# A change to a kernel

A Trainium2 kernel in raw Bass. Each change is traced through the code before it is run; then its result is given, and at the end why.

## The inputs

From the reference program:

~~~python
D_MODEL = 1024
BATCH = 1
SEQ = 512
DEPTH = 1
HEAD_DIM = 128
N_HEADS = D_MODEL // HEAD_DIM
GDN_HEADS = N_HEADS // 2
NSA_HEADS = N_HEADS - GDN_HEADS
GDN_WIDTH = GDN_HEADS * HEAD_DIM
NSA_WIDTH = NSA_HEADS * HEAD_DIM
GDN_CONV = 4
GDN_CHUNK = 64
CMP_BLOCK = 32
CMP_STRIDE = 16
SEL_BLOCK = 64
N_SELECT = 16
WINDOW = 512
Q_BLOCK = 128
D_FF = 2816
FFN_CONV = 3
N_GATES = 3
IN_SPLITS = (GDN_WIDTH, GDN_WIDTH, GDN_WIDTH, GDN_WIDTH, GDN_HEADS, GDN_HEADS,
             NSA_WIDTH, HEAD_DIM, HEAD_DIM, HEAD_DIM, HEAD_DIM, HEAD_DIM, HEAD_DIM,
             N_GATES * NSA_HEADS)
N_IN = 4 * GDN_WIDTH + 2 * GDN_HEADS + NSA_WIDTH + 6 * HEAD_DIM + N_GATES * NSA_HEADS
EPS = 1e-6
NEG_INF = -1e30
FORCE_BONUS = 1e4
CHUNK = 64
N_META = 16
META_PAD = (CHUNK - N_META % CHUNK) % CHUNK
RMS_EPS = 1e-6
GLA_HEADS = 4
GLA_DK = D_MODEL // 8
GLA_DV = D_MODEL // 4
GLA_GATE_RANK = 16
GLA_GATE_NORM = 16.0
GLA_QK = GLA_HEADS * GLA_DK
GLA_VW = GLA_HEADS * GLA_DV
def setup_inputs(seed=0):
    out = dict(first_inputs(seed))
    for name, value in second_inputs(seed + 1).items():
        if name != "x":
            out[name + "_2"] = value
    return out
def setup_inputs(seed=0):
    import zlib
    import numpy as np
    out = dict(_drawn_inputs(seed))
    spreads = {}
    factors = {'norm1_w': 4.274,
     'gdn_out_norm_w': 5.154,
     'nsa_q_norm_w': 8.0,
     'nsa_k_norm_cmp': 29.367,
     'nsa_k_norm_slc': 8.0,
     'nsa_k_norm_win': 8.0,
     'cmp_k_pos': 8.0,
     'cmp_v_pos': 61.259,
     'norm2_w': 3.692,
     'ffn_conv_b': 3.82,
     'gla_b_gate_2': 2.83,
     'gla_norm_w_2': 98.561,
     'ssd_d_2': 200.0,
     'ssd_norm_w_2': 182.304,
     'ln_final_w_2': 22.825,
     'ln_mix_w_2': 3.583,
     'ssd_conv_b_2': 32.753,
     'ln_ffn_w_2': 64.0}
    for name, (base, spread) in spreads.items():
        noise = np.random.default_rng([zlib.crc32(name.encode()), seed]).standard_normal(out[name].shape)
        drawn = base * np.exp(spread * noise) if base else spread * noise
        out[name] = __import__('jax').numpy.asarray(drawn.astype(out[name].dtype))
    for name, factor in factors.items():
        out[name] = (out[name] * factor).astype(out[name].dtype)
    return out
~~~

## The kernel

This version passes the check below. Parts that the changes do not touch are left out, as marked.

~~~python
import concourse.bass as bass
from concourse import mybir
from contextlib import ExitStack
F32 = mybir.dt.float32
R32 = mybir.dt.float32r
U32 = mybir.dt.uint32
B16 = mybir.dt.bfloat16
ALU = mybir.AluOpType
ACT = mybir.ActivationFunctionType
AX = mybir.AxisListType
M, A_, S_ = ALU.mult, ALU.add, ALU.subtract
NEG = -1e30
EPS = 1e-6
class Mark:
    def __init__(self, name, sem, base):
        self.name, self.sem, self.base = name, sem, base
class Line:
    def __init__(self, e):
        self.e, self.met, self.sent, self.end = e, {}, {}, None
    def wait_ge(self, mark, v):
        v += mark.base
        if v > self.met.get(mark.sem.name, 0):
            self.e.wait_ge(mark.sem, v)
            self.met[mark.sem.name] = v
    def then_inc(self, ins, mark):
        ins.then_inc(mark.sem, 1)
        self.sent[mark.name] = self.sent.get(mark.name, 0) + 1
        self.end = (mark, self.sent[mark.name])
    def settle(self):
        self.wait_ge(*self.end)
CHAINS = [
    [("ada_w", 2), ("w1", 24), ("at_s", 48), ("kV_mm", 3), ("ff", 68), ("qk_mm", 12), ("glo_mm", 2), ("vt_mm", 16),
     ("gk_t", 4), ("up_mm", 8), ("dt_mm", 1), ("x_mm", 48), ("gb_mm", 8), ("usk", 12), ("us", 8), ("w2", 8),
     ("wq_mm", 16), ("u_t", 128), ("v_mm", 63), ("vd", 8)],
    [("ada", 22), ("G_mm", 5), ("vm_mm", 4), ("gkd_mm", 4), ("t_mm", 16), ("ijw_mm", 3)],
    [("cmp_h", 4), ("tm_mm", 5), ("g0_mm", 26), ("co_mm", 4), ("gS0_mm", 4), ("dt_c", 2), ("dt_e", 1), ("z_mm", 32),
     ("ab_mm", 96)],
    [("u_mm", 15), ("at_t", 48), ("go_mm", 4), ("gat_mm", 4), ("tM_mm", 4)],
    [("u_all", 15), ("g1_mm", 26), ("wS_mm", 3), ("ga_mm", 16), ("tB_mm", 4)],
    [("me_mm", 1), ("cmp2", 2), ("dc_mm", 2), ("g2_mm", 26), ("go_all", 4), ("gS_mm", 16), ("tBm_mm", 4)],
    [("at_pv", 16), ("go_mm2", 8), ("ss_mm", 32)],
    [("g3_mm", 26), ("gsq_mm", 4), ("cb_mm", 4)],
    [("gall", 4), ("sg_mm", 16)],
    [("scv", 1), ("st_sq", 40)],
    [("hi", 32), ("sco", 16), ("ge_u", 128)],
    [("sc_end", 9), ("wex", 4), ("ph", 64)],
    [("cvs", 12), ("dc_a", 4), ("at_ex", 48), ("c_o", 4), ("fs", 22), ("qk_a", 4), ("vt", 16), ("ga", 16), ("pj_x",
     48), ("gbs", 8), ("mh", 8), ("stg", 96)],
    [("hid", 2), ("me_a", 2), ("g0_sc", 5), ("go_sq", 4), ("fhi", 22), ("gln", 2), ("ge", 8), ("oh", 8), ("dt_x",
     3), ("pj_z", 32)],
    [("me_sq", 1), ("u_sq", 15), ("at_pt", 48), ("go_rt", 4), ("ge_x", 4), ("cv2s", 24)],
    [("u_sr", 5), ("g1_sc", 5), ("go_hi", 4), ("gk_x", 4), ("pj_t", 16)],
    [("w1a", 10), ("g0_ex", 1), ("g2_sc", 5), ("go_c", 8), ("pj_tM", 4)],
# ... lines 54 to 60 stand in the diff
    [("h", 32), ("wsel", 4)],
    [("ve_end", 9), ("ijw", 3)],
    [("w1v", 2), ("blk", 2), ("u_rc", 5), ("at_mx", 48), ("state", 3), ("go_lo", 4), ("fg", 22), ("gcum", 1),
     ("gkn", 4), ("ol", 8), ("cv2", 24), ("ml", 8), ("ab", 96)],
    [("cv", 12), ("tm", 5), ("at_p", 48), ("c_vn", 3), ("flo", 22), ("ge_d", 4), ("dt_av", 1), ("xe", 32)],
    [("u_fin", 15), ("at_lo", 16), ("go_m", 4), ("rd", 16), ("gk_d", 4), ("ss", 32)],
    [("me_v", 2), ("kc", 2), ("me_h", 1), ("g0_dv", 21), ("ge_n", 4), ("pj_cb", 4)],
    [("dc_v", 3), ("g1_dv", 21), ("gk_c", 4), ("xd", 32)],
    [("g2_dv", 21), ("gkd", 4), ("yi", 16)],
    [("g3_dv", 21), ("gS0", 4), ("yp", 16)],
    [("g2_rd", 1), ("g3_rd", 1), ("gat", 4), ("yv", 16)],
    [("gS", 28), ("mrc", 4)],
    [("grc", 4), ("dgd", 4)],
    [("grs", 4), ("yl", 16)],
]
class Sems:
    def __init__(self, nc, ctx):
        self.made = {}
        for row in CHAINS:
            sem, base = ctx.enter_context(nc.semaphore(row[0][0])), 0
            for name, n in row:
                self.made[name] = Mark(name, sem, base)
                base += n
        self.nc, self.ctx = nc, ctx
    def __call__(self, name):
        if name not in self.made:
            self.made[name] = Mark(name, self.ctx.enter_context(self.nc.semaphore(name)), 0)
        return self.made[name]
def weave(*gens):
    gens = [[g, n, 0.0] for g, n in gens]
    while gens:
        for x in list(gens):
            x[2] += x[1]
            while x[2] >= 1:
                x[2] -= 1
                if next(x[0], 0) == 0:
                    gens.remove(x)
                    break
                yield
def together(*gens):
    for _ in weave(*gens):
        pass
def in_turn(*gens):
    alive = list(gens)
    while alive:
        for x in list(alive):
            if next(x, 0) == 0:
                alive.remove(x)
            yield
def ts(e, out, a, s1, op0, s2=None, op1=None):
    if op1 is None:
        return e.tensor_scalar(out, a, s1, None, op0)
    return e.tensor_scalar(out, a, s1, s2, op0, op1)
def stt(e, out, a, x, b, op0, op1):
    return e.scalar_tensor_tensor(out=out, in0=a, scalar=x, in1=b, op0=op0, op1=op1)
def bc(ap, n):
    a = ap.unsqueeze(2)
    return a.to_broadcast([a.shape[0], a.shape[1], n])
def rep(ap, n):
    a = ap.unsqueeze(1)
    return a.to_broadcast([a.shape[0], n, a.shape[2]])
def flat(ap):
    return ap.rearrange("p a b -> p (a b)")
def quad(ap):
    return ap.rearrange("p (a b) -> p a b", a=4)
CONST = {}
GT = 128
ND = 512 - GT
def const_array():
    import numpy as np
    CONST.clear()
    p = np.arange(128)[:, None]
    i = np.arange(128)[None, :]
    ch = (p // 64) == (i // 64)
    parts = [("ident", p == i), ("ones", np.ones((128, 128))), ("upper", p <= i),
             ("cum64", ch & (p <= i)), ("same64", ch)]
    for l in range(7):
        s = 1 << l
# ... lines 139 to 151 left out
    for name, a in parts:
        CONST[name] = (off, a.shape[1])
        off += a.shape[1]
    return np.concatenate([a.astype(np.float32) for _, a in parts], axis=1)
# ... lines 156 to 213 left out
def _build(nc, D, ctx):
    s = Sems(nc, ctx)
    def sb(name, shape, dt=F32, c=ctx):
        return c.enter_context(nc.sbuf_tensor(name, shape, dt))
    cst = sb("cst", [128, D["consts"].shape[1]])
    C = {k: cst[:, o:o + n] for k, (o, n) in CONST.items()}
    cols = sb("cols", [128, D["cols"].shape[1]])
# ... lines 221 to 250 left out
    def norm_bufs(i, c):
        return ([sb(f"nt{j}_{i}", [128, 512], F32, c) for j in range(2)],
                [sb(f"nq{j}_{i}", [128, 512], F32, c) for j in range(3)],
# ... lines 254 to 259 left out
    with ExitStack() as ar:
# ... lines 261 to 281 left out
        with ExitStack() as a2:
# ... lines 283 to 286 left out
            PC = sb("PC", [32, 128], F32, a2)
# ... lines 288 to 303 left out
    with ExitStack() as ar:
        oT = sb("oT", [128, 8, 512], F32, ar)
        qk = sb("qk", [128, 8, 512], F32, ar)
        with ExitStack() as am:
# ... lines 308 to 312 left out
            msk = sb("msk", [128, 1024], U32, am)
# ... lines 314 to 316 left out
            ggs = [sb(f"ggs{j}", [128, 512], F32, am) for j in range(2)]
            km = sb("km", [128, 4, 16], F32, am)
            Gm = sb("Gm", [128, 4, 16], F32, am)
            kdm = sb("kdm", [128, 16], F32, am)
            kdmt = sb("kdmt", [16, 128], F32, am)
            glg = [sb(f"glg{j}", [128, 8], F32, am) for j in range(2)]
            glr = sb("glr", [128, 4], F32, am)
        with ExitStack() as a2:
            oh = sb("oh", [128, 8, 512], R32, a2)
            ol = sb("ol", [128, 8, 512], R32, a2)
            og = sb("og", [128, 8, 512], F32, a2)
    lt, ltm = flat(oT[:, 0:4, :]), oT[:, 4, 0:64]
    g2w = oT[0:16, 5, :]
    glo = flat(oT[:, 6:8, :])[0:16, 0:528]
    ya = qk
    with ExitStack() as ar:
        def a_set(j, c):
            return {n_: sb(f"{n_}{j}", shp, F32, c) for n_, shp in
                    (("xsg", [128, 4, 512]), ("CTm", [128, 2, 512]), ("Bt", [128, 4, 128]), ("cb", [128, 4, 128]),
                     ("yz", [128, 4, 512]))}
        with ExitStack() as a2:
            sets = [a_set(0, a2)]
            yst = [sb(f"yst{j}", [128, 2, 512], R32, a2) for j in range(2)]
            sets.append(a_set(1, a2))
            dtt = sb("dtt", [128, 5, 32], F32, a2)
            av = sb("av", [128, 5, 32], F32, a2)
            ac = sb("ac", [128, 5, 32], F32, a2)
            nac = sb("nac", [128, 4, 32], F32, a2)
            te = sb("te", [128, 9, 32], F32, a2)
            eal = sb("eal", [128, 8, 32], F32, a2)
            eac = sb("eac", [128, 4, 32], F32, a2)
            Bm = sb("Bm", [16, 128], F32, a2)
            cm = sb("cm", [128, 5, 16], F32, a2)
            ms = sb("ms", [128, 48], F32, a2)
            SS = [sb(f"SS{j}", [128, 512], F32, a2) for j in range(2)]
            xd = sb("xd", [128, 512], F32, a2)
            xe = [sb(f"xe{j}", [128, 512], F32, a2) for j in range(2)]
            sg = sb("sgm", [128, 8, 128], F32, a2)
            zt = sb("zt", [128, 512], F32, a2)
            yt = sb("yt", [128, 512], F32, a2)
            dg = sb("dg", [128, 4, 128], F32, a2)
            raw = [sb(f"raw{j}", [128, 532], F32, a2) for j in range(2)]
            cvo = [sb(f"cvo{j}", [128, 528], F32, a2) for j in range(2)]
            BTg = sb("BTg", [128, 528], F32, a2)
            CTg = sb("CTg", [128, 528], F32, a2)
        gsb = sb("gsb", [128, 8, 512], F32, ar)
        with ExitStack() as a2:
            y23 = [sb(f"y23_{j}", [128, 2, 512], R32, a2) for j in range(2)]
        x2 = sb("x2", [128, 8, 512], F32, ar)
        ysl = [sb(f"ysl{j}", [128, 2, 512], R32, ar) for j in range(3)]
        ya2 = sb("ya2", [128, 8, 512], F32, ar)
        mt = [sb(f"mt{j}", [128, 512], F32, ar) for j in range(3)]
        nb[3] = norm_bufs(3, ar)
        sb("up_to_raw", [128, 1532], F32, ar)
        ysl = [sb(f"ysl{j}", [128, 2, 512], R32, ar) for j in range(3, 6)] + ysl
    dtx, al2, xsm = xd[:, 0:160], flat(sg[:, :, :])[:, 0:256], flat(dg[:, :, :])[0:16, :]
    with ExitStack() as ar:
        sb("choice_lists", [128, 8192], F32, ar)
        pqT = sb("pqT", [128, 16, 512], F32, ar)
        sall = sb("sall", [128, 4, 16, 128], F32, ar)
    IN_SALL = {0: 0, 1: 1, 2: 3, 3: 2}
    gsel = sb("gsel", [128, 2, 128], U32)
    with ExitStack() as ar:
        s_ = sb("s_", [128, 16, 128], F32, ar)
        sr = sb("sr", [128, 256], F32, ar)
        top = sb("top", [128, 16, 16], F32, ar)
        tix = sb("tix", [128, 16, 16], U32, ar)
        sel = sb("sel", [128, 3, 128], F32, ar)
        red8 = sb("red8", [128, 2, 8], F32, ar)
        tops = [top, cols[:, 0:256].rearrange("p (n k) -> p n k", n=16), top, top]
        tixs = [tix, cst[:, 256:512].bitcast(U32).rearrange("p (n k) -> p n k", n=16), tix, tix]
        Ah = [sb(f"Ah{j}", [128, 4, 128], F32, ar) for j in range(2)]
        Bh = [sb(f"Bh{j}", [128, 4, 128], F32, ar) for j in range(2)]
        ub = [sb(f"ub{j}", [128, 1024], F32, ar) for j in range(2)]
        stage = [sb(f"stage{j}", [128, 128, 64], F32, ar) for j in range(2)]
        gst = [sb(f"gst{j}", [128, ND], F32, ar) for j in range(2)]
        dot = sb("dot", [128, 128], F32, ar)
    by_h8 = lambda ap: ap.rearrange("p (h k) -> p h k", h=8)
# ... lines 395 to 401 stand in the diff
    eq = flat(s_[:, 0:8, :]).bitcast(B16).rearrange("p (a n) -> p a n", a=16)
    place = cst[:, CONST["lvl0"][0]:CONST["lvl0"][0] + 1024].bitcast(B16).rearrange("p (a n) -> p a n", a=16)
    with ExitStack() as ar:
        gv = [sb(f"gv{j}", [128, 2, ND], F32, ar) for j in range(3)]
        wv = [sb(f"wv{j}", [128, 6, 2, 64], F32, ar) for j in range(3)]
        sb("past_choice", [128, 656], F32, ar)
        sb("ub_kept", [128, 2048], F32, ar)
        ph = [sb(f"ph{j}", [128, 2, ND], R32, ar) for j in range(2)]
        pl = [sb(f"pl{j}", [128, 2, ND], R32, ar) for j in range(2)]
        with ExitStack() as a2:
            ub += [sb(f"ub{j}", [128, 1024], F32, a2) for j in range(2, 6)]
        ub += [flat(s_[:, 8 * j:8 * j + 8, :]) for j in range(2)]
        x3 = sb("x3", [128, 8, 512], F32, ar)
        acc = sb("acc", [128, 1024], F32, ar)
        gwt = sb("gwt", [128, 128], F32, ar)
        fin = sb("fin", [128, 8, 512], F32, ar)
        sb("past_rows", [128, 2048], F32, ar)
        nb[4] = norm_bufs(4, ar)
    plan = _plan()
    SLOT = {(n, i): k for k, (n, i, _, _) in enumerate(plan)}
    PART = {}
    for k, e in enumerate(plan):
        if e[3]:
            PART[k] = len(PART)
    WHOLE = {q: k for k, q in PART.items()}
    freed, used = {}, {}
    def load(y, k):
        name, i, n, parts = plan[k]
        if k >= 4:
            if k - 4 in PART:
                y.wait_ge(s("parts"), PART[k - 4] + 1)
            else:
                y.wait_ge(*freed[k - 4])
        y.e.dma_start(ring[k % 4][:, 0:n], D[name][i][:, 0:n]).then_inc(s(f"ring{k % 4}").sem, 16)
    def loads(y, name, lo, hi):
        for i in range(lo, hi):
            load(y, SLOT[name, i] + 4)
    def high(a, q):
        k = WHOLE[q]
        n = plan[k][2]
        a.wait_ge(s(f"ring{k % 4}"), 16 * (k // 4 + 1))
        if q >= 2:
            a.wait_ge(*used[q - 2])
        a.then_inc(a.e.activation(wh[q % 2][:, 0:n], ring[k % 4][:, 0:n], ACT.Copy), s("whi"))
    def low(v, q):
        k = WHOLE[q]
        n = plan[k][2]
        v.wait_ge(s("whi"), q + 1)
        v.then_inc(v.e.tensor_tensor(wl[q % 2][:, 0:n], ring[k % 4][:, 0:n], wh[q % 2][:, 0:n].bitcast(F32), S_),
                   s("parts"))
    def next_high(a, name, i):
        if PART[SLOT[name, i]] + 2 < len(PART):
            high(a, PART[SLOT[name, i]] + 2)
    def next_low(v, name, i):
        if PART[SLOT[name, i]] + 2 < len(PART):
            low(v, PART[SLOT[name, i]] + 2)
    def take(p, name, i):
        k = SLOT[name, i]
        if k in PART:
            p.wait_ge(s("parts"), PART[k] + 1)
            return wh[PART[k] % 2], wl[PART[k] % 2]
        p.wait_ge(s(f"ring{k % 4}"), 16 * (k // 4 + 1))
        return ring[k % 4]
    def gone(name, i, sem, v):
        k = SLOT[name, i]
        if k in PART:
            used[PART[k]] = (sem, v)
        else:
            freed[k] = (sem, v)
    def end_sc(a):
        a.then_inc(a.e.activation(dots[:, 0:1], C["ones"][:, 0:1], ACT.Copy), s("sc_end"))
    def end_ve(v):
        v.then_inc(v.e.memset(dots[:, 1:2], 0.0), s("ve_end"))
    def arrive(line, k):
        line.wait_ge(s("sc_end"), k)
        line.wait_ge(s("ve_end"), k)
    def mm(p, out, pairs, start=True, stop=True, check=True):
        for i, (l, r) in enumerate(pairs):
            ins = p.e.matmul(out, l, r, start=start and i == 0, stop=stop and i == len(pairs) - 1,
                             skip_group_check=not check)
        return ins
    def mm3(p, out, pairs, start=True, stop=True, check=True):
        each = []
        for (ah, al), (bh, bl) in pairs:
            each += [(ah, bh), (ah, bl), (al, bh)]
        return mm(p, out, each, start, stop, check)
    def tr(p, out, in_):
        k = in_.shape[0]
# ... lines 490 to 523 left out
    def run(g):
        for _ in g:
# ... lines 526 to 531 left out
    def on_all_rows(p, out, r):
        for j in range(4):
            ins = p.e.matmul(out[:, 128 * j:128 * j + 128], r[:, j:j + 1].to_broadcast([128, 128]), ident, start=j == 0,
# ... lines 535 to 603 left out
    def norm_ve(v, i, src, wcol, shift=None, out=None):
# ... lines 605 to 614 left out
        for k in range(8):
            if out is not None:
                v.then_inc(stt(v.e, out[:, k, :], src[:, k, :], wcol[:, k:k + 1], bank[6][:, :], M, M), s("fin"))
# ... lines 618 to 707 left out
    def units_pe(p, x):
# ... lines 709 to 711 left out
        for j in range(lo, hi):
            T, c = unit[j][0].shape[1], 4 * (j - lo)
# ... lines 714 to 719 left out
    def units_all(p, x):
        lo, hi = UNITS[x]
        p.wait_ge(s("u_sr"), x + 1)
        for j in range(lo, hi):
            T, c = unit[j][0].shape[1], 4 * (j - lo)
# ... lines 725 to 728 left out
            else:
                ins = p.e.matmul(bank[4 + j % 3][:, 0:T], ur[0:T, c:c + 1].to_broadcast([T, 128]), ident[0:T, 0:T],
                                 start=True, stop=True)
            p.then_inc(ins, s("u_all"))
    def units_square(a, x):
        for j in range(*UNITS[x]):
# ... lines 735 to 737 left out
            a.then_inc(a.e.activation(rs[j % 4][:, 0:src.shape[1]], src, ACT.Square), s("u_sq"))
    def units_at(x):
        lo, hi = UNITS[x]
        T = unit[lo][0].shape[1]
        return (slice(0, 128), slice(0, 4 * (hi - lo)), unit[lo][1]) if T == 512 else (slice(0, T), slice(0, 1), unit[lo][1])
    def units_root(a, x):
        r, c, _ = units_at(x)
# ... lines 745 to 754 left out
    def units_scale(v, x):
        for j in range(*UNITS[x]):
            src, _, fac = unit[j]
            v.wait_ge(s("u_all"), j + 1)
            v.then_inc(stt(v.e, src, src, fac, bank[4 + j % 3][:, 0:src.shape[1]], M, M), s("u_fin"))
# ... lines 760 to 784 left out
        v.then_inc(v.e.tensor_tensor(blk[:, 0:16, :], src[:, :, 0:31], bc(pos[:, 0:16], 31), A_), s("ve"))
# ... lines 786 to 861 left out
    def win1_pe(p):
        for n in dense(p, "win1", 0, 24, 2, 8, hk, h_ready(0), lambda n: bank[n % 3][:, :],
# ... lines 864 to 877 left out
            for x, at in enumerate((8, 12, 17, 19, 22)):
                if n == at:
# ... lines 880 to 882 left out
                if n == at + 2:
# ... lines 884 to 1052 left out
    def lane_pe(p, j):
        t = chunk(j)
        for _ in range(j):
            yield
        for i, what in enumerate(LANE):
# ... lines 1058 to 1063 left out
            elif what == "g":
                ins = four(p, ps, lambda h: [(sm["g"][:, j, h:h + 1].to_broadcast([128, 128]), C["upper"])])
            elif what == "beta":
                ins = four(p, ps, lambda h: [(sm["beta"][:, j, h:h + 1].to_broadcast([128, 128]), ident)])
# ... lines 1068 to 1085 left out
    def lane_sc(a, j):
# ... lines 1087 to 1092 left out
        for _ in range(j):
# ... lines 1094 to 1115 left out
    def lane_ve(v, j):
        t, dv = chunk(j), s(f"g{j}_dv")
        ps = quad(bank[j][:, :])
        tt = v.e.tensor_tensor
        AT, XT, Y, X = t["AT"][:, :, :], t["XT"][:, :, :], t["Y"][:, :, :], t["X"]
        for _ in range(j):
# ... lines 1122 to 1153 left out
    CHAIN_AT = {x: n for n, x in enumerate(CHAIN) if x}
    def chain_pe(p):
        lanes_read(p)
        for at in CHAIN:
            yield
            if at is None:
                continue
            what, mt = at
# ... lines 1162 to 1204 left out
    def chain_sc(a):
        for n in range(len(CHAIN)):
# ... lines 1207 to 1209 left out
            for mt in range(4):
                t, at = chunk(mt), CHAIN_AT["norm", mt]
# ... lines 1212 to 1216 left out
                if n == at + 1:
# ... lines 1218 to 1222 left out
    def chain_ve(v):
        tt = v.e.tensor_tensor
        for n, step in enumerate(CHAIN):
# ... lines 1226 to 1228 left out
            for mt in range(4):
                t, at = chunk(mt), CHAIN_AT["norm", mt]
# ... lines 1231 to 1245 left out
                if n == at:
# ... lines 1247 to 1277 left out
    def attn_pe(p):
        for n in range(51):
# ... lines 1280 to 1304 left out
            if n >= 5 and n % 3 == 2:
# ... lines 1306 to 1313 left out
                pairs = [(vcmp[0:31, :], PC[0:31, 0:128])]
                pairs += [(tm[:, j, 128 * b:128 * b + 128], PT[b][:, 128 * j:128 * j + 128])
                          for b in range(2) for j in range(mt + 1)]
                p.then_inc(mm(p, pm[:, 128:256], pairs, check=False), s("at_pv"))
# ... lines 1318 to 1358 left out
                v.then_inc(v.e.tensor_reduce(s4[:, 0:1], ps[:, 0:span_of(n)], AX.X, ALU.max), s("ve"))
# ... lines 1360 to 1595 left out
    def gla_in_ve(v):
# ... lines 1597 to 1603 left out
                v.then_inc(v.e.tensor_copy(km[:, n - 4, :], ps[:, 0:16]), s("ve"))
# ... lines 1605 to 1609 left out
        for x in range(2):
            v.wait_ge(s("glo_mm"), x + 1)
            v.wait_ge(s("xsp"), 16)
# ... lines 1613 to 1634 left out
    def logs_sc(a):
        a.wait_ge(s("xsp"), 16)
# ... lines 1637 to 1677 left out
    def gprep_ve(v, h):
        tt = v.e.tensor_tensor
# ... lines 1680 to 1691 left out
        v.then_inc(v.e.tensor_copy(glg[h % 2][:, :].unsqueeze(2), by8(eG)[:, :, 63:64]), s("ve"))
        v.settle()
        v.then_inc(tt(by8(eN), Gh3[:, :, 63:64].to_broadcast([128, 8, 64]), Gh3, S_), s("ge_d"))
# ... lines 1695 to 2138 left out
        tt = v.e.tensor_tensor
# ... lines 2140 to 2168 left out
        tt = v.e.tensor_tensor
# ... lines 2170 to 2191 left out
            v.then_inc(v.e.tensor_copy(flat(ac[:, :, :]), bank[3][:, 0:160]), s("ve"))
# ... lines 2193 to 2202 left out
            v.then_inc(v.e.tensor_copy(te[:, 8, :], x[:, 4, :]), s("ve"))
    def scan_pe(p, t, o):
# ... lines 2205 to 2223 left out
        elif o == 0:
# ... lines 2225 to 2230 left out
            for q in range(2):
                for h in range(4):
                    hx = 8 * g + 4 * q + h
                    ins = mm(p, bank[3 + q][:, 128 * h:128 * h + 128],
                             [(av[:, j, hx:hx + 1].to_broadcast([128, 128]), C["cum64"])], start=h == 0, check=False)
# ... lines 2236 to 2305 left out
        tt = v.e.tensor_tensor
# ... lines 2307 to 2460 left out
        end_sc(a)
    def out2_ve(v):
        tt = v.e.tensor_tensor
        for i in range(6):
            next_low(v, "upssd", i)
        def lower(n):
            v.wait_ge(s("mh"), n + 1)
            v.then_inc(tt(hl[:, n, 16:528], mt[n % 3][:, :], hh[:, n, 16:528].bitcast(F32), S_), s("ml"))
        arrive(v, 7)
        v.wait_ge(s("ya2"), 16)
        for n in range(8):
            m = mt[n % 3][:, :]
            v.wait_ge(s("us"), n + 1)
            v.then_inc(tt(m, gsb[:, n, :], ob[n][:, :], M), s("ve"))
            v.settle()
            v.then_inc(tt(m, m, ya2[:, n, :], A_), s("gm"))
            if n:
                lower(n - 1)
            if n == 5:
                next_low(v, "upssd", 6)
        lower(7)
        next_low(v, "upssd", 7)
        v.wait_ge(s("x2"), 16)
        for n in range(8):
            v.wait_ge(s("w2"), n + 1)
            v.then_inc(tt(x2[:, n, :], x2[:, n, :], ob[n][:, :], A_), s("r2"))
            norm_add(v, 3, n - 1)
            if n in (1, 3, 5):
                next_low(v, "wout2", n // 2)
        norm_mean(v, 3)
        next_low(v, "wout2", 3)
        norm_ve(v, 3, x2, cc["lnffn"])
        end_ve(v)
    def score_part(p, n):
        if n == 0:
            p.wait_ge(s("subk"), 16)
        p.wait_ge(s("pq"), n + 1)
        if n >= 4:
            p.wait_ge(s("sco"), n - 3)
        for j in range(4):
            x = IN_SALL[j]
            ins = mm(p, bank[4 + n % 4][:, 128 * x:128 * x + 128], [(pqT[:, n, 128 * j:128 * j + 128], s_[:, n, :])],
                     start=j == 0, check=False)
        p.then_inc(ins, s("sco_mm"))
    def score_pe(p):
        for n in dense(p, "wq", 0, 16, 2, 8, hk, h_ready(3), lambda n: bank[n % 4][:, :],
                       lambda n: (s("pq"), n - 3) if n >= 4 else None, s("wq_mm"), 0):
            if n >= 2:
                score_part(p, n - 2)
        score_part(p, 14)
        score_part(p, 15)
    def score_sc(a):
        arrive(a, 8)
        for n in range(16):
            if n >= 2 and n % 2 == 0:
                next_high(a, "wq", n // 2 - 1)
            if n >= 2:
                scores_sc(a, n - 2)
        next_high(a, "wq", 7)
        scores_sc(a, 14)
        scores_sc(a, 15)
        a.wait_ge(s("xsp"), 32)
        end_sc(a)
    def scores_sc(a, n):
        a.wait_ge(s("sco_mm"), n + 1)
        a.then_inc(a.e.activation(sall[:, :, n, :], quad(bank[4 + n % 4][:, :]), ACT.Copy), s("sco"))
    def top16(v, vals, idx, src, scratch):
        v.settle()
        v.then_inc(v.e.max(vals[:, 0:8], src), s("ve"))
        v.settle()
        v.then_inc(v.e.max_index(idx[:, 0:8], vals[:, 0:8], src), s("ve"))
        v.then_inc(v.e.match_replace(scratch, vals[:, 0:8], src, -3e38), s("ve"))
        v.settle()
        v.then_inc(v.e.max(vals[:, 8:16], scratch), s("ve"))
        v.settle()
        v.then_inc(v.e.max_index(idx[:, 8:16], vals[:, 8:16], scratch), s("ve"))
    def early_ve(v, n):
# ... lines 2538 to 2543 stand in the diff
        for n in range(16):
            v.wait_ge(s("wq_mm"), n + 1)
            v.then_inc(v.e.tensor_copy(pqT[:, n, :], bank[n % 4][:, :]), s("pq"))
# ... lines 2547 to 2570 stand in the diff
            v.wait_ge(s("sload"), 16 * (j - EARLY + 1))
            for n in range(16):
                top16(v, top[:, n, :], tix[:, n, :], s_[:, n, :], sr[:, 0:128])
                if n % 2:
                    yield
# ... lines 2576 to 2596 stand in the diff
            v.then_inc(ts(v.e, digit[x], pix[:, :, :], by, op), s("ve"))
        v.settle()
        by_kh = lambda ap: ap.rearrange("p (k h) -> p h k", h=8)
        v.then_inc(stt(v.e, by_kh(paf[0]), digit[1], -12.0, digit[0], A_, ALU.max), s("ve"))
        v.then_inc(stt(v.e, digit[2].bitcast(F32), pix[:, :, :], 64.0, digit[2], ALU.is_lt, M), s("ve"))
        v.settle()
        v.then_inc(tt(by_kh(paf[1]), digit[2].bitcast(F32), digit[3], A_), s("ve"))
        yield
        for c in range(2):
            v.settle()
            v.then_inc(tt(eq, rep(paf[c], 16), place, ALU.is_equal), s("ve"))
            yield
            v.settle()
            e4 = eq.rearrange("p a (k h) -> p a k h", h=8)
            v.then_inc(tt(e4, e4, keys[:, c].unsqueeze(2).to_broadcast([128, 16, 16, 8]), M), s("ve"))
            yield
            for n in (8, 4, 2):
                v.settle()
                v.then_inc(tt(eq[:, 0:n, :], eq[:, 0:n, :], eq[:, n:2 * n, :], A_), s("ve"))
            if j >= 2 and c == 0:
                v.wait_ge(s("ijw_mm"), j - 1)
            v.settle()
            v.then_inc(tt(by_h8(sel[:, c, :]), by_kh(eq[:, 0, :]), by_kh(eq[:, 1, :]), A_), s("seld"))
            yield
        w3 = sel[:, 2, :].rearrange("p (h k) -> p h k", h=8)
        v.then_inc(tt(w3, best[:, :, :], best[:, :, 0:1].to_broadcast([128, 8, 16]), S_), s("wdf"))
        v.wait_ge(s("wex"), j + 1)
        v.then_inc(v.e.tensor_reduce(red8[:, 0, :], w3, AX.X, A_), s("ve"))
        v.settle()
        v.then_inc(v.e.reciprocal(red8[:, 1, :], red8[:, 0, :]), s("ve"))
        v.settle()
        v.then_inc(tt(w3, w3, bc(red8[:, 1, :], 16), M), s("wsel"))
        if j == 0:
            v.then_inc(stt(v.e, gsel[:, 0, :], sel[:, 0, :], 128.0, sel[:, 1, :], M, A_), s("gsel"))
            v.wait_ge(s("wsel"), 1)
            v.then_inc(v.e.tensor_copy(gsel[:, 1, :].bitcast(F32), sel[:, 2, :]), s("gsel"))
        yield
    def top_sy(y, j):
        if j >= EARLY:
            y.wait_ge(s("seld"), 2 * j)
            y.wait_ge(s(f"ssp{j % 2}"), 16)
            y.e.dma_start(s_[:, :, :], sd_[j].rearrange("p (a b) -> p a b", a=16)).then_inc(s("sload").sem, 16)
        yield from top_idle(j)
    def quads(j):
        return [(32 * j + q - 32, q) for q in range(32)]
    WST = 192, 176
    def hot_pe(p, j):
        yield
        yield
        p.wait_ge(s("wsel"), j + 1)
        if j == 1:
            p.wait_ge(s("hT"), 2)
        else:
            p.wait_ge(s("ijw"), j - 1)
        for c in range(3):
            ins = tr(p, bank[4][:, 128 * c:128 * c + 128], sel[:, c, :])
        p.then_inc(ins, s("ijw_mm"))
        yield
        yield
        yield
        for t, q in quads(j):
            if t >= 3:
                p.wait_ge(s("stg"), t - 2)
            p.wait_ge(s("ab"), t + 1)
            for z in range(4):
                ins = mm(p, bank[5 + t % 3][:, 128 * z:128 * z + 128], [(Ah[t % 2][:, z, :], Bh[t % 2][:, z, :])],
                         start=z == 0, check=False)
            p.then_inc(ins, s("ab_mm"))
            yield
        yield
    def hot_sc(a, j):
        for _ in range(5):
            yield
        if j == 1:
            a.wait_ge(s("ssp0"), 16)
            a.wait_ge(s("ssp1"), 16)
        for t, q in quads(j):
            b, place = t // 16, stage[t // 16 % 2]
# ... lines 2675 to 2681 left out
    def hot_ve(v, j):
        for _ in range(3):
# ... lines 2684 to 2689 left out
        for t, q in quads(j):
            if t >= 2:
                v.wait_ge(s("ab_mm"), t - 1)
            v.e.tensor_tensor(Bh[t % 2][:, :, :], rep(C["iota"], 4), bc(ijw[:, 1, 4 * q:4 * q + 4], 128), ALU.is_equal)
# ... lines 2694 to 2699 left out
        for _ in range(3):
# ... lines 2701 to 2713 left out
        for q in range(32):
            yield
            if q in (16, 18, 20, 22):
                spill(y, 2 * j - 2, (q - 16) // 2)
        yield
    ROWS = 0, 16, 32, 64, 68
    def choose(turn, top, hot, rows, start):
        yield from turn
        yield from top(0)
        yield from top(1)
        yield from weave((hot(1), 1), (top(2), 0.75), (rows(ROWS[0], ROWS[1]), 0.4))
        yield from weave((hot(2), 1), (top(3), 0.75), (rows(ROWS[1], ROWS[2]), 0.4))
        yield from weave((hot(3), 1), (rows(ROWS[2], ROWS[3]), 0.8))
        yield from rows(ROWS[3], ROWS[4])
        yield from start
    def turn_idle():
        for _ in range(8):
            yield
    def rows_idle(n0, n1):
        for _ in range(n0, n1):
            yield
    def rows_sy(y, n0, n1):
        for n in range(n0, n1):
            if n0 == ROWS[3] and n - n0 == 0:
                spill(y, 5, 0)
            if n0 == ROWS[3] and n - n0 == 3:
                for i in range(3):
                    fetch(y, i)
            yield
    def rows_ve(v, n0, n1):
        for n in range(n0, n1):
            gather_ve(v, n)
            yield
    def choose_pe(p):
        yield from choose(turn_pe(p), top_idle, lambda j: hot_pe(p, j), rows_idle, start_pe(p))
    def choose_sc(a):
        yield from choose(turn_sc(a), lambda j: top_sc(a, j), lambda j: hot_sc(a, j), rows_idle, start_sc(a))
    def choose_ve(v):
        yield from choose(turn_idle(), lambda j: top_ve(v, j), lambda j: hot_ve(v, j), lambda m, n: rows_ve(v, m, n),
                          start_ve(v))
    def choose_sy(y):
        yield from choose(turn_idle(), lambda j: top_sy(y, j), lambda j: hot_sy(y, j), lambda m, n: rows_sy(y, m, n),
                          start_sy(y))
    def u_pe(p):
        for t in range(128):
            if t % 2 == 0:
                w = tiles(take(p, "u", t // 2), 2, 8)
            if t >= 4:
                p.wait_ge(s("ge_u"), t - 3)
            mm3(p, bank[t % 4][:, 0:ND], [(w(t % 2, k), hkd(k)) for k in range(4)], stop=False)
            yield
            p.then_inc(mm3(p, bank[t % 4][:, 0:ND], [(w(t % 2, k), hkd(k)) for k in range(4, 8)], start=False), s("u_t"))
            if t % 2:
                gone("u", t // 2, s("u_t"), t + 1)
            yield
    def u_sc(a):
        for t in range(128):
            yield
            if t % 2:
                next_high(a, "u", t // 2)
            a.wait_ge(s("u_t"), t + 1)
            if t >= 2:
                a.wait_ge(s(f"gst{t % 2}"), 16 * (t // 2))
            a.then_inc(a.e.activation(gst[t % 2][:, :], bank[t % 4][:, 0:ND], ACT.Gelu_apprx_tanh), s("ge_u"))
            yield
    def u_ve(v):
        for t in range(128):
            if t > 2 and t % 2 == 0:
                next_low(v, "u", t // 2 - 1)
            yield
            yield
        next_low(v, "u", 63)
    def u_sy(y):
        for t in range(128):
            if t % 2 == 0:
                loads(y, "u", t // 2, t // 2 + 1)
            yield
# ... lines 2791 to 2797 stand in the diff
        a.wait_ge(s("ssp0"), 16)
        together((u_sc(a), 1), (choose_sc(a), CHOOSE))
    def experts_ve(v):
        arrive(v, 9)
        next_low(v, "u", 0)
        together((u_ve(v), 1), (choose_ve(v), CHOOSE))
    vbank = [bank[(4 + d) % 8] for d in range(8)]
    def fetch(y, i):
        if i < 3:
            y.wait_ge(s("ab_mm"), 96)
            y.wait_ge(s("gd"), RT)
            y.wait_ge(s("wst0"), WST[0])
            y.wait_ge(s("wst1"), 128)
            y.wait_ge(s("wfirst"), 16)
            for b in range(2):
                y.wait_ge(s(f"gst{b}"), 16 * (i + 1))
        else:
            y.wait_ge(s("pl"), i - 2)
            y.wait_ge(s("wst1"), WST[1])
            for b in range(2):
                y.wait_ge(s(f"gst{b}"), 16 * (i + 1))
        y.e.dma_start(gv[i % 3][:, :, :], gd_[i]).then_inc(s(f"gv{i % 3}").sem, 16)
        y.e.dma_start(wv[i % 3][:, :, :, :].rearrange("p b x t -> p b (x t)"),
                      wd_[:, i].rearrange("b i x t -> i b (x t)")).then_inc(s(f"gv{i % 3}").sem, 16)
    def weigh(v, i):
        v.wait_ge(s(f"gv{i % 3}"), 32 * (i // 3 + 1))
        g4 = gv[i % 3][:, :, :].rearrange("p x (b t) -> p x b t", b=6)
        for x in range(2):
            ins = v.e.tensor_tensor(g4[:, x], g4[:, x], wv[i % 3][:, :, x, :], M)
        v.then_inc(ins, s("gw"))
    def upper(a, i):
        a.wait_ge(s("gw"), i + 1)
        if i >= 2:
            a.wait_ge(s("v_mm"), i - 1)
        a.then_inc(a.e.activation(ph[i % 2][:, :, :], gv[i % 3][:, :, :], ACT.Copy), s("ph"))
    def lower(v, i):
        v.wait_ge(s("ph"), i + 1)
        v.then_inc(v.e.tensor_tensor(pl[i % 2][:, :, :], gv[i % 3][:, :, :], ph[i % 2][:, :, :].bitcast(F32), S_), s("pl"))
    def turn_pe(p):
        p.wait_ge(s("sco"), 14)
        for x in range(2):
            for k in range(4 * x, 4 * x + 4):
                for n_, h_ in enumerate((hh, hl)):
                    ins = p.e.matmul(bank[4 + x][:, 128 * (k % 4):128 * (k % 4) + 128], h_[:, k, 16:16 + GT].bitcast(F32),
                                     ident, start=k % 4 == 0 and n_ == 0, stop=True, skip_group_check=True)
            p.then_inc(ins, s("hT_mm"))
        yield from turn_idle()
    def turn_sc(a):
        yield
        yield
        for x in range(2):
            a.wait_ge(s("hT_mm"), x + 1)
            a.then_inc(a.e.activation(hT[:, 4 * x:4 * x + 4, :], quad(bank[4 + x][:, :]), ACT.Copy), s("hT"))
        for _ in range(6):
            yield
    RT, RU = ROWS[-2:]
    def ub_of(n):
        if n < ROWS[2]:
            return n % 2
        return (0, 1, 6, 7)[(n - ROWS[2]) % 4] if n < RT else (2, 3, 4, 5, 0, 1)[(n - RT) % 6]
    def gather_po(g):
        g.wait_ge(s("gsel"), 2)
        for n in range(256):
            if n == RT:
                g.wait_ge(s("wst0"), WST[0])
            if n == ROWS[2] + 2:
                g.wait_ge(s("seld"), 8)
            if 2 <= n < ROWS[2] + 2:
                g.wait_ge(s("gd"), n - 1)
            elif ROWS[2] + 4 <= n < RT:
                g.wait_ge(s("gd"), n - 3)
            elif n >= RT + 4:
                g.wait_ge(s("gd"), n - 5)
            b = ub_of(n)
            g.e.indirect_dma_start(ub[b][:, :], None, D["urow" if n < 128 else "vrow"],
                                   bass.IndirectOffsetOnAxis(gsel[:, 0, n % 128:n % 128 + 1], 0)
                                   ).then_inc(s(f"ub{b}").sem, 16)
    GATHER_AT = [range(RU + (256 - RU) * i // 61, RU + (256 - RU) * (i + 1) // 61) if i < 61 else () for i in range(64)]
    def gather_ve(v, n):
        b, m = ub_of(n), n % 128
        u = ub[b][:, :]
        if n == 0:
            v.wait_ge(s("hT"), 2)
        v.wait_ge(s(f"ub{b}"), 16 * (sum(ub_of(k) == b for k in range(n)) + 1))
# ... lines 2882 to 2903 left out
    def start_idle():
        for _ in range(7):
            yield
    def start_sy(y):
# ... lines 2908 to 2910 left out
        for _ in range(4):
# ... lines 2912 to 2914 left out
    def start_sc(a):
        for _ in range(6):
# ... lines 2917 to 2920 left out
    def start_ve(v):
        for _ in range(5):
# ... lines 2923 to 2961 left out
    def v_ve(v):
# ... lines 2963 to 2977 left out
        norm_ve(v, 4, x3, cc["lnfin"], out=fin)
    def v_sy(y):
# ... lines 2980 to 2986 left out
        for d in range(8):
            y.wait_ge(s("fin"), d + 1)
            y.e.dma_start(D["out"][:, d, :], fin[:, d, :]).then_inc(s("out").sem, 16)
# ... lines 2990 to 3026 left out
    def sync(e):
# ... lines 3028 to 3052 left out
        y.e.dma_start(xd_, x1[:, :, :]).then_inc(s("xsp").sem, 16)
        arrive(y, 4)
        y.e.dma_start(msk[:, :], D["masks"]).then_inc(s("msk").sem, 16)
        y.wait_ge(s("xsp"), 16)
# ... lines 3057 to 3114 left out
        y.e.dma_start(xd_, x2[:, :, :]).then_inc(s("xsp").sem, 16)
# ... lines 3116 to 3119 left out
        together((u_sy(y), 1), (choose_sy(y), CHOOSE))
# ... lines 3121 to 3131 left out
def _layout(I):
    import numpy as np
    f = {k: np.asarray(v) for k, v in I.items()}
    g = {k: (v[0] if v.shape[0] == 1 else v) for k, v in f.items()}
    def fm(W, per):
        K, N = W.shape
        a = W.reshape(K // 128, 128, N // 128 // per, per, 128)
        return np.ascontiguousarray(a.transpose(2, 1, 3, 0, 4)).reshape(N // 128 // per, 128, -1)
    def tmj(W, n):
        K, N = W.shape
# ... lines 3142 to 3208 left out
    for name, a in parts:
        COLS[name] = (off, a.shape[1])
        off += a.shape[1]
    o["cols"] = np.ascontiguousarray(np.concatenate([a for _, a in parts], axis=1))
# ... lines 3213 to 3216 left out
def kernel(**inputs):
# ... lines 3218 to 3224 left out
    for name, a in arrays.items():
        D[name] = nc.dram_tensor("in_" + name, a.shape, _mybir.dt.from_np(a.dtype), kind="ExternalInput").ap()
# ... lines 3227 to 3231 left out
~~~

## The check

Each version is built for the chip and then run in the instruction-level simulator with its race detector on. The run must end, and the outputs must be finite and agree with the reference within bounds. A version can fail by a data race, a semaphore race, a deadlock, NaN or inf, wrong values, a read of memory that it has not written, or a refusal by the build. The simulator fills memory that was never written with NaN and refuses most reads of bytes that still belong to an earlier tile.

## Change 1, to the kernel above

~~~diff
--- before.py
+++ after.py
@@ -54,7 +54,7 @@
     [("at_hi", 16), ("gsq", 8), ("pj_tB", 4)],
     [("g1_ex", 1), ("g3_sc", 5), ("grt", 4), ("pj_tBm", 4)],
     [("g2_ex", 1), ("g3_ex", 1), ("sga", 16)],
-    [("ve", 1261), ("fin", 8)],
+    [("ve", 1289), ("fin", 8)],
     [("ada_sum", 22), ("go_rc", 4), ("r1", 8), ("fc", 44), ("qk_v", 8), ("glo", 2), ("G", 5), ("vm", 4), ("om", 8), ("up", 8), ("raw0", 2), ("dt_v", 2), ("ctm", 8), ("gm", 8), ("r2", 8), ("pq", 16), ("seld", 8),
      ("gw", 64), ("fr", 8)],
     [("mods", 1), ("nq", 32), ("wdf", 4), ("pl", 64)],
@@ -395,7 +395,9 @@
     spare = hlu[:, :, 16:16 + GT]
     ijw = spare[:, 0:3, :]
     paf = [spare[:, 3 + c, 0:64].bitcast(B16) for c in range(2)]
-    best, pix = by_h8(spare[:, 5, :]), by_h8(spare[:, 6, :].bitcast(U32))
+    bests = [by_h8(Bh[0][:, 2 * j, :]) for j in range(2)] + [by_h8(spare[:, 5, :])] * 2
+    pixs = [by_h8(Bh[0][:, 2 * j + 1, :].bitcast(U32)) for j in range(2)] + [by_h8(spare[:, 6, :].bitcast(U32))] * 2
+    early = [ub[j][:, 0:896].rearrange("p (h c) -> p h c", h=8) for j in range(2)]
     hT = hhu[:, :, 16:16 + GT]
     cand = flat(s_[:, 0:7, :]).rearrange("p (h c) -> p h c", h=8)
     digit = [by_h8(s_[:, 8 + x, :].bitcast(U32)) for x in range(4)]
@@ -2538,6 +2540,22 @@
         v.wait_ge(s("sco"), n + 1)
         for j in range(2):
             top16(v, tops[j][:, n, :], tixs[j][:, n, :], sall[:, IN_SALL[j], n, :], sr[:, 0:128])
+    def early_pairs_ve(v, j, h):
+        v.settle()
+        pairs = tops[j][:, 2 * h:2 * h + 2, :]
+        for a0, a1, nb_, at in ((0, 4, 16, 0), (4, 16, 4, 64)):
+            shape = [128, a1 - a0, nb_]
+            v.then_inc(v.e.tensor_tensor(early[j][:, h, at:at + (a1 - a0) * nb_].rearrange("p (a b) -> p a b", b=nb_),
+                                         pairs[:, 0, a0:a1].unsqueeze(2).to_broadcast(shape),
+                                         pairs[:, 1, 0:nb_].unsqueeze(1).to_broadcast(shape), A_), s("ve"))
+        top16(v, bests[j][:, h, :], pixs[j][:, h, :], early[j][:, h, :], sr[:, 0:112])
+    def early_turn_ve(v, n):
+        early_ve(v, n)
+        if n == 1:
+            v.wait_ge(s("xsp"), 32)
+        if n % 2:
+            for j in range(2):
+                early_pairs_ve(v, j, n // 2)
     def score_ve(v):
         arrive(v, 8)
         v.then_inc(v.e.tensor_copy(place, bc(C["iota"][:, 0:16], 128)), s("ve"))
@@ -2547,24 +2565,24 @@
             if n % 2:
                 next_low(v, "wq", n // 2)
             if n >= 3:
-                early_ve(v, n - 3)
+                early_turn_ve(v, n - 3)
         for n in range(13, 16):
-            early_ve(v, n)
+            early_turn_ve(v, n)
         end_ve(v)
     EARLY = 2
     def top_idle(j):
-        for _ in range((11 if j >= EARLY else 0) + 1 + 8 + 1 + 6 + 1):
+        for _ in range((11 + 8 if j >= EARLY else 0) + 1 + 1 + 6 + 1):
             yield
     def top_sc(a, j):
         w3 = sel[:, 2, :].rearrange("p (h k) -> p h k", h=8)
-        for _ in range((11 if j >= EARLY else 0) + 1 + 8 + 1 + 6):
+        for _ in range((11 + 8 if j >= EARLY else 0) + 1 + 1 + 6):
             yield
         a.wait_ge(s("wdf"), j + 1)
         a.then_inc(a.e.activation(w3, w3, ACT.Exp), s("wex"))
         yield
     def top_ve(v, j):
         tt = v.e.tensor_tensor
-        top, tix = tops[j], tixs[j]
+        top, tix, best, pix = tops[j], tixs[j], bests[j], pixs[j]
         if j >= EARLY:
             for _ in range(3):
                 yield
@@ -2576,21 +2594,23 @@
         v.settle()
         if j == 0:
             v.wait_ge(s("hT_mm"), 2)
-        pairs = top[:, :, :].rearrange("p (h c) k -> p h c k", c=2)
-        for a0, a1, nb_, at in ((0, 4, 16, 0), (4, 16, 4, 64)):
-            shape = [128, 8, a1 - a0, nb_]
-            v.then_inc(tt(cand[:, :, at:at + (a1 - a0) * nb_].rearrange("p h (a b) -> p h a b", b=nb_),
-                          pairs[:, :, 0, a0:a1].unsqueeze(3).to_broadcast(shape),
-                          pairs[:, :, 1, 0:nb_].unsqueeze(2).to_broadcast(shape), A_), s("ve"))
-        v.settle()
+        if j >= EARLY:
+            pairs = top[:, :, :].rearrange("p (h c) k -> p h c k", c=2)
+            for a0, a1, nb_, at in ((0, 4, 16, 0), (4, 16, 4, 64)):
+                shape = [128, 8, a1 - a0, nb_]
+                v.then_inc(tt(cand[:, :, at:at + (a1 - a0) * nb_].rearrange("p h (a b) -> p h a b", b=nb_),
+                              pairs[:, :, 0, a0:a1].unsqueeze(3).to_broadcast(shape),
+                              pairs[:, :, 1, 0:nb_].unsqueeze(2).to_broadcast(shape), A_), s("ve"))
+            v.settle()
         keys = flat(top[:, 0:8, :]).bitcast(B16)[:, 0:256].rearrange("p (c a h) -> p c a h", c=2, a=16)
         for c in range(2):
             v.then_inc(v.e.tensor_copy(keys[:, c].rearrange("p a h -> p h a"),
                                        tix[:, :, :].rearrange("p (h c) k -> p h c k", c=2)[:, :, c, :]), s("ve"))
         yield
-        for h in range(8):
-            top16(v, best[:, h, :], pix[:, h, :], cand[:, h, :], sr[:, 0:112])
-            yield
+        if j >= EARLY:
+            for h in range(8):
+                top16(v, best[:, h, :], pix[:, h, :], cand[:, h, :], sr[:, 0:112])
+                yield
         v.settle()
         for x, (op, by) in enumerate(((ALU.logical_shift_right, 4), (ALU.logical_shift_right, 2), (ALU.bitwise_and, 12),
                                       (ALU.bitwise_and, 3))):
@@ -2791,7 +2811,7 @@
             y.wait_ge(s("ge_u"), t + 1)
             y.e.dma_start(gd_[t // 2][:, t % 2, :], gst[t % 2][:, :]).then_inc(s(f"gst{t % 2}").sem, 16)
             yield
-    CHOOSE = 1.14
+    CHOOSE = 1.07
     def experts_pe(p):
         together((u_pe(p), 1), (choose_pe(p), CHOOSE))
     def experts_sc(a):
~~~

### Trace

**1. The hunks.**
- `CHAINS`: `ve` goes from 1261 to 1289, which moves the base of `fin`.
- `best`/`pix` become per-j lists. j=0,1 live in `Bh[0]` slices 0..3, and j=2,3 stay in `spare`. A new `early[j]` is `ub[j][:, 0:896]` viewed as 8 x 112.
- New `early_pairs_ve` and `early_turn_ve` build candidate sums and their top 16 during scoring, with a wait `xsp >= 32` at n == 1.
- `score_ve` calls `early_turn_ve` instead of `early_ve`.
- `top_idle` and `top_sc` get new yield counts.
- `top_ve` selects `best`, `pix` per j, and runs the pair sums and the eight `top16` only for j >= 2.
- `CHOOSE` goes from 1.14 to 1.07.

**2. The `ve` count.** `top16` sends five increments. Before, j=0 and j=1 each sent 2 (pair sums) + 8*5 = 42, so 84 together. Now each (j, h) sends 2 + 5 = 7, and 16 of them send 112. The difference is 28, and 1261 + 28 = 1289. The added settles and waits send nothing. `fin` therefore starts exactly where `ve` ends.

**3. Where do the new buffers lie?** In fp32 columns from the arena base, `gsel` takes 0..256 and `s_` 256..2304. Then `sr` ends at 2560, `top` at 2816, `tix` at 3072, `sel` at 3456, `red8` at 3472 and `Ah` at 4496. `Bh[0]` is 4496..5008, `Bh[1]` ends at 5520, and `ub[0]`, `ub[1]` take 5520..7568. `choice_lists` reserves 8192 columns below `pqT`, so neither `pqT` nor `sall` is hit by the early writes.

**4. Older tenants.** In the preceding arena `gsb` is 0..4096 and `x2` is 4096..8192, after the inner stacks close. `Bh[0]` and `ub` overlap `x2`. Can the early writes destroy `x2` before its spill `dma_start(xd_, x2[:, :, :])` has read it? At n=0 `early_turn_ve` only runs `early_ve`, which writes `top`, `tix`, `cols`, `cst` and `sr`, none above column 4096. At n=1 it waits `xsp >= 32` before the first `early_pairs_ve`. The first spill supplies 16 and the `x2` spill the next 16, and the code already uses 32 in `score_sc` for this purpose. The full completion count of a DMA means its data has landed, as the Trainium skill's page "DMA: Bandwidth & Descriptors" states. Compute readers of `x2` are closed by `arrive(v, 8)`, since both engines end the norm stage first.

**5. Can the new wait block for ever?** Vector now waits for the spill in the middle of scoring, after `next_low(wq, 1)`. A cycle would need the sync queue to wait, ahead of the spill, for something vector sends later, such as the `parts` of late `wq` tiles. The lines before the spill are left out. The printed order is spill, then four unseen lines, then the `u` loop. Scalar already waits for the same value at the end of scoring, which shows it arrives, but not how early. This stays the one unclosed point, and no printed line puts a late vector result before the spill.

**6. Data flow of the early work.** For n=1, h=0: `pairs = tops[j][:, 0:2, :]`, both rows just written by `early_ve` for n=0 and n=1, with `v.settle()` first. For n=7, h=3 reads rows 6,7; for n=15, h=7 reads rows 14,15. The sums fill 4*16 = 64 columns at 0 and 12*4 = 48 at 64, covering all 112. Operands are [128,4,1] and [128,1,16] broadcast to [128,4,16], then [128,12,4]. These match the old per-head layout, so `pix` decodes identically. All inputs start at partition 0 in SBUF and are fp32.

**7. Same-engine order.** The skill's VectorE page warns that DRAIN does not make a read-after-write safe. `top16` settles before its first max, which covers both sums. It settles again before each later dependent read. `match_replace` overwrites `sr` only after a settle that followed the previous `max_index` on `sr`. The next pair's sums go to another `early` row after another settle.

**8. Lifetime of `Bh[0]`.** The slices are 0,1 for j=0 and 2,3 for j=1. The first other writer is `hot_ve` for j=1, t=0, which follows both `top(0)` and `top(1)` in `choose`. The last read of `bests[1]` is the `w3` subtraction, which sends `wdf`; vector then waits `wex`, sent after scalar waited `wdf`. `pixs` reads carry `ve` and are settled. Nothing overwrites them too soon.

**9. Lifetime of `ub`.** `gather_po` starts at `gsel >= 2`, sent at the end of `top_ve(0)`. Every `early` read increments `ve` and is settled before that, so the gathers during `top(1)` hit dead bytes.

**10. Removed code for j < 2.** The settle after the pair sums is gone. `keys` overwrites `top[:, 0:8]`, whose readers were the pair sums, now finished in scoring; the settle at the head and `hT_mm >= 2` both remain. Is `paf` in `spare` still safe from `turn_pe`, which reads `hl`? The retained `hT_mm` wait covers it. `digit` and `eq` write `s_`, whose score readers end before `sc_end` 9, met by `arrive(v, 9)`. `cand` is unused there.

**11. Yields.** `top_ve` for j<2 yields 1 + 1 + 6 + 1 = 9, and `top_idle` gives 9. `top_sc` gives 8 and a last one, 9. For j>=2 vector has 3 + 8 + 1 + 8 + 1 + 6 + 1 = 28, and idle 19 + 9 = 28. `wdf` still falls in the segment where scalar waits for it.

**12. `CHOOSE`.** The choose sequence is 8 + 18 + (38+28+16)*2 + (38+32) + 4 + 7 = 271 yields, formerly 287. At 1.07 it ends near 253 of the 256 `u` yields; formerly 287/1.14 = 252. The fetches sit near 247 instead of 245, and their `gst >= 48` was met many steps earlier. The same constant drives all engines, so the interleave agrees between them.

**13. Names.** `ub` has two members when `early` is built. `bests`, `pixs` and `early` are closures defined first, and no printed line still needs the old outer `best` or `pix`.

**14. Weighing.** Count, yields, shapes and lifetimes close. The riskiest access is the early write of `ub` and `Bh[0]` over `x2`, closed by `v.wait_ge(s("xsp"), 32)`. The residual risk is a deadlock through the unseen sync lines ahead of the spill. The forecast is that the version passes.

Verdict before the run: it passes the check (chance of passing: 82 in 100).

### Result

The version passed the check. It also gave the right result on a Trainium2 chip.

## Why change 1 passed

A near version read memory that it had not written, or went out of bounds:

~~~text
RuntimeError: Attempt to read data for sbuf tensor fin (id: 255) accessed memory that's potentially conflicting with
  - stage1 (line 217, 
~~~

From that version to this one:

~~~diff
--- before.py
+++ after.py
@@ -55,5 +55,5 @@
     [("g1_ex", 1), ("g3_sc", 5), ("grt", 4), ("pj_tBm", 4)],
     [("g2_ex", 1), ("g3_ex", 1), ("sga", 16)],
-    [("ve", 1261), ("fin", 8)],
+    [("ve", 1289), ("fin", 8)],
     [("ada_sum", 22), ("go_rc", 4), ("r1", 8), ("fc", 44), ("qk_v", 8), ("glo", 2), ("G", 5), ("vm", 4), ("om", 8), ("up", 8), ("raw0", 2), ("dt_v", 2), ("ctm", 8), ("gm", 8), ("r2", 8), ("pq", 16), ("seld", 8),
      ("gw", 64), ("fr", 8)],
~~~

The easiest place to break is the shared semaphore row `("ve", 1289), ("fin", 8)`. `Sems` places `fin` at base 1289, so a wait for `fin` d+1 is really a wait for 1289+d+1. `ve` must therefore send exactly 1289 increments in all.

The change moves that count. For j=0,1 the old code sent 2 + 8*5 = 42 each, 84 together. The new code sends 2 + 5 = 7 for each of 16 (j, h) pairs, 112. 1261 + 28 = 1289.

The near version differs only in keeping 1261. Its eight `fin` waits then ask for 1262 to 1269, which plain `ve` increments reach before the first `fin` is sent. `y.wait_ge(s("fin"), d + 1)` no longer guards `fin[:, d, :]`. The message reports a read of `fin` whose bytes conflict with `stage1`, an earlier tenant. The reader is likely the output `dma_start`; the message shown does not name it. The deciding rule comes from the code: the chain counts before a mark in its row add up to its base.

The other risk is early writes to `ub` and `Bh[0]` over `x2`. `v.wait_ge(s("xsp"), 32)` orders them after the spill. Removing that wait was not run.

The trace in hindsight. The forecast was right. Step 2 decided it: the recount 84 to 112 gives 28, and 1261 + 28 = 1289, the very line the near version lacks. Steps 3, 4, 8 and 9 close the reuse of `ub` and `Bh[0]`. The yields (9 and 28) and the totals 271 and 287 recount correctly. Step 5 rested on left-out sync lines ahead of and after the spill; the pass settles that the wait on `xsp` in mid-scoring does not deadlock.

To carry over. When a change adds or removes increments on a semaphore that several marks share in turn, recount them over every loop and compare with the declared count, because a count left too low lets the next mark's waits pass early.
